# A change to a kernel

A Trainium2 kernel in raw Bass. Each change is traced through the code before it is run; then its result is given, and at the end why.

## The inputs

From the reference program:

~~~python
D_MODEL = 1024
BATCH = 1
SEQ = 512
DEPTH = 2
DEC_BATCH = 8
DEC_SEQ = 8
PAST_LEN = 4096
PAGE_SIZE = 128
N_MIXERS = 2
N_A_LAYERS = (DEPTH + 1) // 2
N_B_LAYERS = DEPTH // 2
CHUNK = 128
A_HEADS = 4
A_WIDTH = 3 * D_MODEL
A_HEAD_DIM = A_WIDTH // A_HEADS
CONV_WIDTH = 3
B_WIDTH = D_MODEL
N_GROUPS = 4
EXPERTS_PER_GROUP = 4
N_EXPERTS = N_GROUPS * EXPERTS_PER_GROUP
TOP_K_INNER = 2
D_EXPERT = D_MODEL // 4
PLE_DIM = 256
LN_EPS = 1e-5
DEEPNORM_ALPHA = (2 * DEPTH) ** 0.25
DEEPNORM_BETA = (8 * DEPTH) ** -0.25
kernel_name = "hybrid_chunkgmlp_shortconv_hmoe_step"
_drawn_inputs = setup_inputs
def setup_inputs(seed: int = 0) -> dict:
    key = jax.random.key(seed)
    ks = jax.random.split(key, 32)
    f32 = jnp.float32
    def nrm(k, shape, scale):
        return jax.random.normal(k, shape, f32) * scale
    return {
        "x_prompt": nrm(ks[0], (BATCH, SEQ, D_MODEL), 1.0),
        "x_sample": nrm(ks[1], (DEC_BATCH, DEC_SEQ, D_MODEL), 1.0),
        "state_conv": nrm(ks[2], (N_B_LAYERS, DEC_BATCH, CONV_WIDTH - 1, B_WIDTH), 1.0),
        "p_prompt": nrm(ks[3], (DEPTH, BATCH, SEQ, PLE_DIM), 1.0),
        "p_sample": nrm(ks[4], (DEPTH, DEC_BATCH, DEC_SEQ, PLE_DIM), 1.0),
        "a_w_in": nrm(ks[5], (N_A_LAYERS, D_MODEL, 2 * A_WIDTH), D_MODEL ** -0.5),
        "a_b_in": nrm(ks[6], (N_A_LAYERS, 2 * A_WIDTH), 0.02),
        "a_ln_g": 1.0 + nrm(ks[7], (N_A_LAYERS, A_WIDTH), 0.05),
        "a_ln_b": nrm(ks[8], (N_A_LAYERS, A_WIDTH), 0.02),
        "a_w_s": nrm(ks[9], (N_A_LAYERS, A_HEADS, CHUNK, CHUNK), 0.5 * CHUNK ** -0.5),
        "a_b_s": 1.0 + nrm(ks[10], (N_A_LAYERS, A_HEADS, CHUNK), 0.1),
        "a_w_out": nrm(ks[11], (N_A_LAYERS, A_WIDTH, D_MODEL), DEEPNORM_BETA * A_WIDTH ** -0.5),
        "b_w_in": nrm(ks[12], (N_B_LAYERS, D_MODEL, 3 * B_WIDTH), D_MODEL ** -0.5),
        "b_conv_w": nrm(ks[13], (N_B_LAYERS, CONV_WIDTH, B_WIDTH), CONV_WIDTH ** -0.5),
        "b_w_out": nrm(ks[14], (N_B_LAYERS, B_WIDTH, D_MODEL), DEEPNORM_BETA * B_WIDTH ** -0.5),
        "ln1_g": 1.0 + nrm(ks[15], (DEPTH, D_MODEL), 0.05),
        "ln1_b": nrm(ks[16], (DEPTH, D_MODEL), 0.02),
        "ln2_g": 1.0 + nrm(ks[17], (DEPTH, D_MODEL), 0.05),
        "ln2_b": nrm(ks[18], (DEPTH, D_MODEL), 0.02),
        "moe_w_group": nrm(ks[19], (DEPTH, D_MODEL, N_GROUPS), D_MODEL ** -0.5),
        "moe_b_group": nrm(ks[20], (DEPTH, N_GROUPS), 0.01),
        "moe_w_expert": nrm(ks[21], (DEPTH, D_MODEL, N_EXPERTS), D_MODEL ** -0.5),
        "moe_b_expert": nrm(ks[22], (DEPTH, N_EXPERTS), 0.01),
        "moe_w_gate_up": nrm(ks[23], (DEPTH, N_EXPERTS, D_MODEL, 2 * D_EXPERT), D_MODEL ** -0.5),
        "moe_w_down": nrm(ks[24], (DEPTH, N_EXPERTS, D_EXPERT, D_MODEL), DEEPNORM_BETA * D_EXPERT ** -0.5),
        "ple_w_gate": nrm(ks[25], (DEPTH, D_MODEL, D_MODEL), D_MODEL ** -0.5),
        "ple_b_gate": nrm(ks[26], (DEPTH, D_MODEL), 0.02),
        "ple_w_proj": nrm(ks[27], (DEPTH, PLE_DIM, D_MODEL), DEEPNORM_BETA * PLE_DIM ** -0.5),
    }
def setup_inputs(seed=0):
    import zlib
    import numpy as np
    out = dict(_drawn_inputs(seed))
    spreads = {}
    factors = {'a_ln_b': 2.884, 'moe_b_group': 24.546, 'moe_b_expert': 20.254, 'ple_b_gate': 8.0}
    for name, (base, spread) in spreads.items():
        noise = np.random.default_rng([zlib.crc32(name.encode()), seed]).standard_normal(out[name].shape)
        drawn = base * np.exp(spread * noise) if base else spread * noise
        out[name] = __import__('jax').numpy.asarray(drawn.astype(out[name].dtype))
    for name, factor in factors.items():
        out[name] = (out[name] * factor).astype(out[name].dtype)
    return out
~~~

## The kernel

This version passes the check below. Parts that the changes do not touch are left out, as marked.

~~~python
import concourse.bass as bass
from concourse import mybir
from contextlib import ExitStack
P = 128
D = 1024
KT = D // P
TP, TS = 512, 64
T = TP + TS
NT = 5
HALF = T // 2
AW = 3072
NH = 4
# ... lines 13 to 19 left out
UNIT = 2048
CAP = 128
OVF = 8
SLOT_TILES = NE + OVF
ROUND = 4
# ... lines 25 to 30 stand in the diff
U_E = [U_P[0] + 4, 0]
EU = 3 * NE
U_G = [U_E[0] + EU, 0]
U_CH = U_G[0] + 4
# ... lines 35 to 46 left out
AHEAD = 3
XB = 2 * NT
class Chain:
    def __init__(self, eng, sem):
        self.eng, self.sem, self.base, self.k, self.it, self.per = eng, sem, 0, 0, 0, 0
    def enter(self, it, per):
        self.base, self.it, self.per, self.k = self.base + self.k, it, per, 0
    def leave(self, n):
        assert self.k == self.per, (self.k, self.per)
        self.base, self.k, self.it, self.per = self.base + self.per * n, 0, 0, 0
    def link(self, ins):
        self.k += 1
        ins.then_inc(self.sem, 1)
        self.eng.wait_ge(self.sem, self.base + self.k + (self.it * self.per if self.per else 0))
def trunk(nc, x_in, outs):
    f32, f32r, i32, u32 = mybir.dt.float32, mybir.dt.float32r, mybir.dt.int32, mybir.dt.uint32
    ACT, ALU, AX = mybir.ActivationFunctionType, mybir.AluOpType, mybir.AxisListType
    ds = bass.ds
    x_prompt = x_in["x_prompt"][0].rearrange("(i p) d -> p i d", p=P)
    x_sample = x_in["x_sample"].rearrange("b s d -> (b s) d")
    w_in = x_in["a_w_in"][0]
# ... lines 68 to 70 left out
    v_dram = nc.dram_tensor("v_scratch", (NT, P, AW), f32).ap()
# ... lines 72 to 80 left out
    def at(name, shape, dt, off):
        return nc.alloc_sbuf_tensor_at(name, shape, dt, offset=off)
    def new(name, shape, dt=f32):
        n = 4
        for s in shape[1:]:
            n *= s
        off = top[0]
        top[0] += (n + 31) // 32 * 32
        return at(name, shape, dt, off)
    NCOL = 128
    XCOLS = KT * T + 64
    raw = new("w_raw", [P, 4, UNIT])
    whi = new("w_hi", [P, 4, UNIT], f32r)
    wlo = new("w_lo", [P, 4, UNIT], f32r)
    XT0 = top[0]
    xT = new("xT", [P, XCOLS])
    XH0 = top[0]
    xhi = new("x_hi", [P, XCOLS], f32r)
    xlo = new("x_lo", [P, XCOLS], f32r)
    XH1 = top[0]
    ident = new("ident", [P, P])
    ones = new("ones", [P, P])
    ones_r = new("ones_r", [P, P], f32r)
    iota = new("iota", [P, P])
    rowval = new("row_value", [P, 2, NT])
    iota_e = new("iota_e", [P, NE])
    below_r = new("below_r", [P, P], f32r)
    earlier = new("earlier_or_equal", [P, 4, 4])
    later = new("later", [P, 4, 4])
    thresholds = new("thresholds", [P, 4])
    ovf_base = new("overflow_base", [P, NE])
    valid = new("valid", [P, NT])
    eps = new("eps", [P, 1])
    cols = new("cols", [P, NCOL])
    WS0 = top[0]
# ... lines 116 to 122 stand in the diff
    idx = new("slot_token", [P, SLOT_TILES], u32)
    row_idx = new("slot_row", [P, SLOT_TILES], u32)
    wtop = new("top_weights", [P, 2, NT])
    n_ovf = new("n_overflow", [1, 1], i32)
    ovf_e = new("overflow_expert", [1, OVF], i32)
    S0 = top[0]
    C_BU, C_BG, C_CW, C_G2, C_B2, C_G1, C_B1 = 0, 24, 40, 64, 80, 96, 112
    xin = at("x_rows_in", [P, NT, D], f32, S0)
    colsrc = at("cols_src", [NCOL, P], f32, S0 + 20480)
    wsrc = at("w_spatial_src", [P, NH, P], f32, S0 + 20992)
# ... lines 133 to 139 stand in the diff
    gb = at("v_ln", [P, 2, 512], f32, S0 + 33280)
    gb0 = at("v_ln0", [P, 2, 512], f32, S0 + 10240)
    conv = at("conv", [P, KT, T], f32, S0 + 23200)
    HP = 2 + TP + RB * (2 + SB)
    cx = at("conv_in", [P, 2, HP], f32, S0 + 18432)
    c_sb = at("c_gate", [P, 2, T], f32, S0)
    past = at("past_src", [RB * 2, D], f32, S0 + 4608)
    pastT = at("pastT", [P, KT, RB * 2], f32, S0 + 8704)
    last_o = at("conv_last_rows", [2 + 2 * RB, D], f32, WS0)
    last = at("conv_last", [P, KT, 2 + 2 * RB], f32, WS0 + 4096)
    ghi = at("g_hi", [P, ROUND, T], f32r, S0)
    glo = at("g_lo", [P, ROUND, T], f32r, S0 + 9216)
    xtok = at("x_tok", [P, NT, D], f32, S0 + 23040)
    ppT = at("ple_projT", [P, KT, T], f32, S0)
    sgm = at("ple_gate", [P, 2, T], f32, S0 + 18432)
    wr = at("w_router", [P, KT, 20], f32, S0 + 43520)
    wb = at("w_router_shift", [P, KT, 20], f32, S0 + 44160)
    gwr = at("w_router_scaled", [P, KT, 40], f32r, S0 + 44800)
    br = at("b_router", [P, 20], f32, S0 + 46080)
    o_sb = at("y_rows", [P, 2, D], f32, S0)
    def xh(name, shape, dt, off):
        n = 4
        for s in shape[1:]:
            n *= s
        assert XH0 + off + n <= XH1, name
        return at(name, shape, dt, XH0 + off)
# ... lines 166 to 172 left out
    def xt(name, shape, dt=f32):
        n = 4
        for s in shape[1:]:
# ... lines 176 to 179 left out
        return at(name, shape, dt, XT0 + off)
# ... lines 181 to 218 left out
    with ctx:
        ps = ctx.enter_context(nc.psum_tensor("ps", [P, 8, 512], f32))
        def sem(name):
            return ctx.enter_context(nc.semaphore(name))
# ... lines 223 to 230 left out
        hi_done, split_done = sem("w_hi_done"), sem("w_split_done")
        eu_used = sem("expert_unit_used")
        mt_done = sem("pair_done")
        ident_ok, xs_sum, xs_scaled = sem("ident_ready"), sem("x_summed"), sem("x_alpha_ready")
        const_ok, cols_ok, ws_t, ws_cp, ws_ok = sem("consts_ready"), sem("cols_ready"), sem("ws_turned"), sem("ws_copied"), sem("ws_ready")
# ... lines 236 to 242 stand in the diff
        pp_done = sem("ple_proj_copied")
        st_ok, sq_ok, rs_ok, nz_ok, ng_ok, nb_ok = sem("stats_ready"), sem("std_ready"), sem("rstd_ready"), sem("normed"), sem("norm_scaled"), sem("norm_done")
        nd_ok, ln_ok = sem("last_norms_done"), sem("ln_params_scaled")
# ... lines 246 to 262 left out
        def tok(i):
            return P if i < NT - 1 else TS
        def w8(w, j, k, c0, n=P):
            return w[:, j, k * 256 + c0:k * 256 + c0 + n]
        def w4(w, j, k, c0, n=P):
            return w[:, j, k * 512 + c0:k * 512 + c0 + n]
        def xk(x, k, c0, n):
            return x[:, k * T + c0:k * T + c0 + n]
# ... lines 271 to 285 left out
        def p_parts(dst, g):
            if g == 2:
                return dst[:, :, TP:], ps[:, 7, 0:2 * TS].rearrange("p (k t) -> p k t", k=2)
            return (dst[:, :, 2 * P * g:2 * P * g + 2 * P].rearrange("p k (i t) -> p i k t", t=P),
# ... lines 290 to 296 left out
        def tiles_through(d):
            if d < U_P[0]:
                r, j = divmod(d - U_A, 4)
# ... lines 300 to 306 left out
        def wait_used(eng, d, it=0, step=0):
            for l in range(DEPTH):
                if U_E[l] + 4 <= d < U_G[l] + 4:
                    eng.wait_ge(eu_used, it * step + (EU * l + d - U_E[l] - 3))
                    return
# ... lines 312 to 323 stand in the diff
            def load_unit(d, j, src, n=UNIT, shape=None, it=None, wait=None):
                if wait is not None:
                    sp.wait_ge(split_done, wait)
                sp.dma_start(raw[:, j, 0:n] if shape is None else raw[:, j, 0:n].rearrange("p (k c) -> p k c", c=shape),
                             src).then_inc(wld[j], 16)
            def cols8(w, c0):
                return w[:, ds(c0, 256)].rearrange("(k p) c -> p k c", p=P)
            def rows4(w, r0, c0):
                return w[ds(r0, 512), c0:c0 + 512].rearrange("(k p) c -> p k c", p=P)
# ... lines 333 to 346 stand in the diff
                for j in range(2):
                    load_unit(0, 2 + j, rows4(w_out, it * 512, 512 * j), shape=512, wait=it * 4 + (U_A + 2 + j - 3))
            for l in range(DEPTH):
                for j in range(4):
                    load_unit(0, j, x_in["ple_w_proj"][l][:, 256 * j:256 * j + 256].rearrange("(k p) c -> p k c", p=P),
                              n=512, shape=256, wait=U_P[l] + j - 3)
                g_src, d_src = x_in["moe_w_gate_up"][l], x_in["moe_w_down"][l]
                def expert_load(e, src, width, it=None):
                    d = U_E[l] + e
                    sp.wait_ge(split_done, d - 3 if it is None else it * 12 + (d - 3))
# ... lines 357 to 366 left out
                with sp.Fori(0, 3) as it:
# ... lines 368 to 373 left out
                with sp.If(n > 0):
                    sp.wait_ge(split_done, U_G[l])
                    def ovf_load(i):
                        e = sp.value_load(ovf_e[0:1, ds(i, 1)], min_val=0, max_val=NE - 1)
                        for a in range(2):
                            sp.dma_start(raw[:, a, :].rearrange("p (k c) -> p k c", c=2 * F),
                                         g_src[ds(e, 1), 512 * a:512 * a + 512, :].rearrange("e (k p) c -> p (e k) c", p=P)).then_inc(ov_ld[l], 16)
                        sp.dma_start(raw[:, 2, :].rearrange("p (k c) -> p k c", c=D),
                                     d_src[ds(e, 1), :, :].rearrange("e (k p) c -> p (e k) c", p=P)).then_inc(ov_ld[l], 16)
                    ovf_load(0)
                    with sp.Fori(1, OVF) as i:
# ... lines 385 to 387 left out
                for j in range(4):
                    load_unit(0, j, cols8(x_in["ple_w_gate"][l], 256 * j), shape=256, wait=U_G[l] + j - 3)
# ... lines 390 to 397 left out
                if l == 0:
                    with sp.Fori(0, 2) as it:
                        for j in range(4):
                            load_unit(0, j, cols8(bw_in, it * 512 + (D * (1 + j % 2) + 256 * (j // 2))), shape=256,
                                      wait=it * 4 + (U_CH + j - 3))
                    with sp.Fori(0, BR) as it:
                        for j in range(2):
                            load_unit(0, j, cols8(bw_in, it * 512 + 256 * j), shape=256, wait=it * 4 + (U_B + j - 3))
                        for j in range(2):
                            load_unit(0, 2 + j, rows4(bw_out, it * 512, 512 * j), shape=512, wait=it * 4 + (U_B + 2 + j - 3))
            for i in range(NT):
                sp.wait_ge(out_cp, i + 1)
                dst = y_prompt[:, i, :] if i < 4 else y_sample
                sp.dma_start(dst, o_sb[0:tok(i), i % 2, :]).then_inc(out_st[i % 2], 16)
# ... lines 412 to 414 left out
        def _(pool):
# ... lines 416 to 420 left out
            pool.dma_start(bvb[:, :], x_in["a_b_in"][0:1, AW:2 * AW].to_broadcast([P, AW])).then_inc(bv_ld, 16)
            pool.memset(xhi[:, KT * T:].bitcast(f32), 0.0)
            pool.memset(xlo[:, KT * T:].bitcast(f32), 0.0)
            ch.link(pool.memset(xT[:, KT * T:], 0.0))
            pool.memset(xin[TS:P, 4, :], 0.0).then_inc(ident_ok, 1)
            pool.wait_ge(ident_ok, 2)
            pool.dma_start(colsrc[0:24, :], x_in["a_b_in"][0, 0:AW].rearrange("(f p) -> f p", p=P)).then_inc(small_ld, 16)
# ... lines 428 to 449 left out
            pool.iota(ovf_base[:, :], pattern=[[-P, NE]], base=NE * CAP - CAP, channel_multiplier=0, allow_small_or_imprecise_dtypes=True)
            pool.iota(iota_e[:, :], pattern=[[P, NE]], base=0, channel_multiplier=0, allow_small_or_imprecise_dtypes=True)
# ... lines 452 to 462 stand in the diff
            def vparams(r, out=gb):
                for n, name in enumerate(("a_ln_g", "a_ln_b")):
                    pool.dma_start(out[:, n, :], x_in[name][0:1, ds(r * 512, 512)].to_broadcast([P, 512])).then_inc(vc_ld, 16)
            def vstate(r):
                pool.dma_start(v_state_p[:, ds(r * 512, 512)], vc[:, 3, :]).then_inc(vstate_st, 16)
                pool.dma_start(v_state_s[:, ds(r * 512, 512)], vc[0:TS, 4, :]).then_inc(vstate_st, 16)
            v_store(0)
            pool.wait_ge(ws_cp, 1)
            pool.affine_select(out=wst[:, :, :], in_=wst[:, :, :], compare_op=ALU.is_ge, fill=0.0, base=0,
                               pattern=[[0, NH], [1, P]], channel_multiplier=-1).then_inc(ws_ok, 1)
            pool.wait_ge(ws_ok, 1)
            for b in range(RB):
                pool.dma_start(wss[SB * b:SB * b + SB, :, SB * b:SB * b + SB], wst[0:SB, :, 0:SB]).then_inc(blk_ld, 16)
# ... lines 476 to 490 stand in the diff
                pool.dma_start(br[:, 0:4], x_in["moe_b_group"][l:l + 1, :].to_broadcast([P, 4])).then_inc(wr_ld, 16)
                pool.dma_start(br[:, 4:20], x_in["moe_b_expert"][l:l + 1, :].to_broadcast([P, 16])).then_inc(wr_ld, 16)
            router_loads(0)
            with pool.Fori(0, AR - 1) as r:
# ... lines 495 to 503 left out
            for l in range(DEPTH):
# ... lines 505 to 508 left out
                pool.dma_start(p_tok[0:TS, 4, :], x_in["p_sample"][l].rearrange("b s d -> (b s) d")).then_inc(p_ld, 16)
# ... lines 510 to 514 left out
                for n, i in enumerate((0, 1, 2, 4)):
# ... lines 516 to 522 left out
                    pool.tensor_tensor(xtok[0:t, i, :], xtok[0:t, i, :], lnp[0:t, 1, :], ALU.add).then_inc(nb_ok, 1)
# ... lines 524 to 561 left out
                for i in range(3, NT):
                    t = tok(i)
                    pool.wait_ge(ym_ok, 2 * l + i - 2)
                    pool.tensor_tensor(xtok[0:t, i, :], xtok[0:t, i, :], yrows(i, t, 0), ALU.add).then_inc(cb_ok, 1)
# ... lines 566 to 574 left out
        def _(act):
            def hi(d, it=0, step=0):
                j = d % 4
                n = 512 if U_P[0] <= d < U_E[0] or U_P[1] <= d < U_E[1] else UNIT
                assert step % 4 == 0
                act.wait_ge(wld[j], it * (4 * step) + loads_of_slot(d))
                wait_used(act, d, it, step)
                act.activation(whi[:, j, 0:n], raw[:, j, 0:n], ACT.Copy).then_inc(hi_done, 1)
            for i in range(NT):
                act.wait_ge(tr_done, TR_IN + i + 1)
                for b in range(2):
                    src = ps[:, turned_bank(TR_IN + i) + b, :].rearrange("p (k t) -> p k t", t=P)[:, :, 0:tok(i)]
                    dst = xhi[:, 0:KT * T].rearrange("p (k t) -> p k t", t=T)[:, 4 * b:4 * b + 4, P * i:P * i + tok(i)]
                    act.activation(dst, src, ACT.Copy).then_inc(xhi_ok, 1)
                if i == 0:
# ... lines 590 to 614 stand in the diff
                for fl in range(ROUND):
                    act.wait_ge(gl_done, it * (ROUND * step) + (ROUND * r + fl - 1)) if (r or step or fl >= 2) else None
                    act.wait_ge(mt_done, it * (12 * step) + (M_A + 12 * r + fl + 1))
                    act.wait_ge(cols_ok, 1)
                    act.activation(halves(gf[:, fl % 2, :]), pair(fl % 2), ACT.Gelu,
                                   bias=cols[:, ds(it * (ROUND * step) + (C_BU + ROUND * r + fl), 1)]).then_inc(u_done, 1)
                    if fl % 2 == 0:
                        split(fl // 2)
                    act.wait_ge(gm_done, it * (ROUND * step) + (ROUND * r + fl + 1))
                    act.activation(ghi[:, fl, :], gf[:, fl % 2, :], ACT.Copy).then_inc(gh_done, 1)
# ... lines 625 to 631 stand in the diff
            a_round(AR - 1, 0, 0, lambda j: hi(U_P[0] - 4 + j + AHEAD) if j < 3 else None)
            act.wait_ge(vstate_st, 32 * AR)
            def norm_tile(l, which, i):
# ... lines 635 to 638 left out
                if which == 0:
                    b = rows_bank(i)
                    dst, src = xtok[0:t, i, :].rearrange("p (b t) -> p b t", b=2), ps[0:t, b:b + 2, :]
                else:
                    dst, src = xtok[0:t, i, :], xtok[0:t, i, :]
                act.activation(dst, src, ACT.Identity, bias=nmr[0:t, i:i + 1], scale=rstd[0:t, i:i + 1]).then_inc(nz_ok, 1)
            for l in range(DEPTH):
                def p_hi(g):
                    act.wait_ge(p_turn, 3 * l + g + 1)
                    dst, src = p_parts(pThi, g)
                    act.activation(dst, src, ACT.Copy).then_inc(ph_ok, 1)
# ... lines 650 to 668 left out
                hi(U_P[l] + 2)
                hi(U_P[l] + 3)
# ... lines 671 to 674 left out
                hi(U_E[l])
                proj_out(2)
                hi(U_E[l] + 1)
# ... lines 678 to 755 left out
                def x_hi(wait_sem, value):
                    act.wait_ge(wait_sem, value)
                    for k in range(KT):
                        if wait_sem is xT_ok:
                            act.wait_ge(xT_ok, value + k)
                        act.activation(xk(xhi, k, 0, T), xk(xT, k, 0, T), ACT.Copy).then_inc(xhi_ok, 1)
                x_hi(xT_ok, KT * l + 1)
                for j in range(4):
                    if U_G[l] + j + AHEAD < U_END:
                        hi(U_G[l] + j + AHEAD)
# ... lines 766 to 772 left out
                if l == 0:
                    act.wait_ge(mt_done, M_G[0] + KT)
                    x_hi(pe_ok, KT)
                    for jj in range(4):
# ... lines 777 to 781 left out
                        hi(U_CH + 2 * jj + AHEAD)
                        hi(U_CH + 2 * jj + 1 + AHEAD)
                    for r in range(BR):
                        for fl in range(ROUND):
# ... lines 786 to 788 left out
                            if r < BR - 1 or fl < 3:
                                hi(U_B + 4 * r + fl + AHEAD)
# ... lines 791 to 802 left out
        def _(dve):
            ch = Chain(dve, dch)
            def lo(d, it=0, step=0):
                j = d % 4
                n = 512 if U_P[0] <= d < U_E[0] or U_P[1] <= d < U_E[1] else UNIT
                dve.wait_ge(hi_done, it * step + (d + 1))
                dve.tensor_tensor(wlo[:, j, 0:n], raw[:, j, 0:n], whi[:, j, 0:n].bitcast(f32), ALU.subtract).then_inc(split_done, 1)
            for i in range(NT):
                for b in range(2):
                    src = ps[:, turned_bank(TR_IN + i) + b, :].rearrange("p (k t) -> p k t", t=P)[:, :, 0:tok(i)]
                    h, low = [x[:, 0:KT * T].rearrange("p (k t) -> p k t", t=T)[:, 4 * b:4 * b + 4, P * i:P * i + tok(i)] for x in (xhi, xlo)]
                    dve.wait_ge(xhi_ok, 2 * i + b + 1)
                    dve.tensor_tensor(low, src, h.bitcast(f32), ALU.subtract).then_inc(xlo_ok, 1)
                if i == 0:
                    lo(0)
            for d in range(1, 4):
                lo(d)
            def x_again():
                dve.wait_ge(xlo_ok, 2 * NT)
                for c in range(4):
                    s = slice(c * 2 * T, (c + 1) * 2 * T)
                    dve.tensor_tensor(xT[:, s], xhi[:, s].bitcast(f32), xlo[:, s].bitcast(f32), ALU.add).then_inc(xs_sum, 1)
            def small_tables():
# ... lines 826 to 829 left out
                dve.wait_ge(ws_ld, 32)
                dve.tensor_copy(bss[:, :, 0:P], bsrc[:, :, :])
                for h in range(NH):
# ... lines 833 to 866 stand in the diff
            dve.tensor_scalar(rstd[:, :], mv[:, :, 1], EPS, None, ALU.add).then_inc(rs_ok, 1)
            dve.wait_ge(sq_ok, 1)
            ch.link(dve.reciprocal(rstd[:, :], rstd[:, :]))
            def v_norm(i, g=gb):
# ... lines 871 to 873 left out
                dve.scalar_tensor_tensor(out=vc[0:t, i, :], in0=vc[0:t, i, :], scalar=rstd[0:t, i:i + 1], in1=g[0:t, 1, :],
                                         op0=ALU.mult, op1=ALU.add).then_inc(vn_ok, 1)
            def gate_product(r, fl, it, step, split):
# ... lines 877 to 881 left out
                dve.tensor_tensor(gf[:, fl % 2, TP:T], gf[:, fl % 2, TP:T], ps[:, b + 1, 0:TS], ALU.mult).then_inc(gm_done, 1)
# ... lines 883 to 888 left out
            def add_out(m0, o0, mo, it=0, step=0):
# ... lines 890 to 892 left out
                x = halves(xk(xT, mo, 0, T))
                dve.tensor_tensor(x, x, pair(mo % 2), ALU.add).then_inc(o_done, 1)
# ... lines 895 to 920 left out
            a_round(0, 0, 0, lambda j: lo(U_A + j + AHEAD))
            with dve.Fori(0, AR - 2) as it:
                ch.enter(it, NT)
                a_round(1, it, 1, lambda j: lo(U_A + 4 + j + AHEAD, it, 4))
            ch.leave(AR - 2)
            router_weights(0)
            a_round(AR - 1, 0, 0, lambda j: lo(U_P[0] - 4 + j + AHEAD), last=True)
# ... lines 928 to 931 left out
                dve.scalar_tensor_tensor(out=nmr[0:t, i:i + 1], in0=mv[0:t, i, 0:1], scalar=-1.0, in1=rstd[0:t, i:i + 1],
                                         op0=ALU.mult, op1=ALU.mult).then_inc(rs_ok, 1)
# ... lines 934 to 940 stand in the diff
                    for h in range(2):
                        ins = dve.bn_stats(vstat[0:t, i, h, :], ps[0:t, b + h, :])
                    ch.link(ins)
                    dve.bn_aggr(mv[0:t, i, :], vstat[0:t, i, 0:2, :].rearrange("p a b -> p (a b)")).then_inc(st_ok, 1)
                def p_low(g):
                    dve.wait_ge(ph_ok, 3 * l + g + 1)
                    dst, src = p_parts(pTlo, g)
                    dve.tensor_tensor(dst, src, p_parts(pThi, g)[0].bitcast(f32), ALU.subtract).then_inc(pl_ok, 1)
# ... lines 949 to 951 left out
                def scale_of(i):
# ... lines 953 to 956 left out
                    dve.tensor_tensor(xtok[0:t, i, :], xtok[0:t, i, :], lnp[0:t, 1, :], ALU.add).then_inc(nd_ok, 1)
                lg20 = lg[:, :, :, :].rearrange("p t g j -> p t (g j)")
                def select(a, b):
# ... lines 960 to 962 left out
                    ch.link(dve.tensor_tensor(lg20[:, a:b, :], raw_lg[:, :, 0:20], bsum[:, :].unsqueeze(1).to_broadcast([P, n, 20]), ALU.add))
                    ch.link(dve.tensor_tensor(lg20[:, a:b, :], lg20[:, a:b, :], raw_lg[:, :, 20:40], ALU.add))
# ... lines 965 to 974 left out
                    ch.link(dve.tensor_reduce(out=rank_c[:, 5 * a:5 * b, :].rearrange("p q j -> p (q j)"),
                                              in_=won.rearrange("p q c i -> p q (c i)"), op=ALU.add, axis=AX.X))
# ... lines 977 to 991 left out
                def slots_of(a, b):
# ... lines 993 to 997 left out
                    for k in range(2):
                        ins = dve.tensor_reduce(out=rk[:, k, a:b], in_=t16[:, k, a:b, :], op=ALU.add, axis=AX.X)
# ... lines 1000 to 1035 left out
                dve.scalar_tensor_tensor(out=idx[:, 0:NE], in0=shift[:, 0:NE], scalar=float(T), in1=row_v, op0=ALU.add, op1=ALU.subtract).then_inc(idx_ok, 1)
                dve.tensor_scalar(row_idx[:, 0:NE], row_v, -1.0, 2.0 * T, ALU.mult, ALU.add).then_inc(row_ok, 1)
# ... lines 1038 to 1099 left out
                with dve.If(n > 0):
# ... lines 1101 to 1132 left out
                    dve.tensor_scalar(row_idx[:, NE:], ovf_v, -1.0, 2.0 * T, ALU.mult, ALU.add).then_inc(o["idxcopied"], 1)
# ... lines 1134 to 1140 left out
                for i in range(NT + 1):
                    if i < NT:
# ... lines 1143 to 1152 left out
                        dve.bn_aggr(mv[0:t, i, :], vstat[0:t, i, 0:2, :].rearrange("p a b -> p (a b)")).then_inc(st_ok, 1)
# ... lines 1154 to 1156 left out
                for k in range(KT):
                    x, c = xk(xT, k, 0, T), KT * l + k
                    dve.tensor_scalar(x, x, cols[:, C_G2 + c:C_G2 + c + 1], cols[:, C_B2 + c:C_B2 + c + 1], ALU.mult, ALU.add).then_inc(xT_ok, 1)
                def x_lo(n):
                    for k in range(KT):
                        dve.wait_ge(xhi_ok, n + k + 1)
                        dve.tensor_tensor(xk(xlo, k, 0, T), xk(xT, k, 0, T), xk(xhi, k, 0, T).bitcast(f32), ALU.subtract).then_inc(xlo_ok, 1)
                x_lo(XB + 2 * KT * l)
                for j in range(4):
                    if U_G[l] + j + AHEAD < U_END:
                        lo(U_G[l] + j + AHEAD)
                    for m in range(2):
# ... lines 1169 to 1171 left out
                        dve.tensor_tensor(xk(xT, mo, 0, T), xk(xT, mo, 0, T), sgm[:, m, :], ALU.add).then_inc(pe_ok, 1)
                if l == 0:
# ... lines 1174 to 1198 left out
                    for jj in range(4):
# ... lines 1200 to 1204 left out
                        lo(U_CH + 2 * jj + 1 + AHEAD)
                    for r in range(BR):
                        for fl in range(ROUND):
# ... lines 1208 to 1211 left out
                            if fl < 3:
                                lo(U_B + 4 * r + fl + AHEAD)
                        if r == BR - 2:
                            router_weights(1)
                        for mo in range(KT if r < BR - 1 else 0):
                            if mo == 6:
                                lo(U_B + 4 * r + 3 + AHEAD)
                            add_out(M_B + 12 * r, O_A + KT * r, mo)
        @block.tensor
        def _(pe):
# ... lines 1222 to 1226 left out
            def turn_cols(n, i):
                b = turned_bank(n)
                for k in range(KT):
                    ins = pe.transpose(ps[:, b + k // 4, (k % 4) * P:(k % 4) * P + P], xk(xT, k, P * i, P), ident[:, :])
                ins.then_inc(tr_done, 1)
            def products(out, terms, opens=True, closes=True):
                for n, (sh, sl, mh, ml) in enumerate(terms):
                    first, final = opens and n == 0, closes and n == len(terms) - 1
                    pe.matmul(out, sh, mh, start=first, stop=False)
                    pe.matmul(out, sh, ml, start=False, stop=False)
                    ins = pe.matmul(out, sl, mh, start=False, stop=final)
                return ins
            def dense_tile(par, j, c0, kn, wview, xh_, xl_, xview, k0=0, k1=None):
                k1 = kn if k1 is None else k1
                for h in range(2):
                    ins = products(ps[:, 2 * par + h, 0:HALF],
                                   [(wview(whi, j, k, c0), wview(wlo, j, k, c0), xview(xh_, k, h), xview(xl_, k, h)) for k in range(k0, k1)],
                                   k0 == 0, k1 == kn)
                return ins
            def xview(x, k, h):
                return xk(x, k, HALF * h, HALF)
            def first_tile(x0):
                for k in range(KT):
                    pe.wait_ge(xlo_ok, x0 + k + 1)
                    ins = dense_tile(0, 0, 0, KT, w8, xhi, xlo, xview, k, k + 1)
# ... lines 1252 to 1262 left out
            def small_turns():
                pe.wait_ge(xlo_ok, 2 * NT)
                pe.wait_ge(small_ld, 112)
                pe.wait_ge(ws_ld, 32)
                pe.transpose(ps[:, 4, 0:NCOL], colsrc[:, :], ident[0:NCOL, 0:NCOL])
# ... lines 1268 to 1293 stand in the diff
            pe.wait_ge(blk_ld, 16 * RB)
            def spatial(r, fl, it, step):
                q = it * (ROUND * step) + (ROUND * r + fl)
# ... lines 1297 to 1303 left out
                row = bsx[:, ds(h, 1), 0:P].to_broadcast([P, 4, P])
                row_s = bsx[:, ds(h, 1), P:].to_broadcast([P, 2, TS])
                w_s = wss[:, ds(h, 1), :].to_broadcast([TS, 2, TS])
                out_s = ps[:, b + 1, 0:2 * TS].rearrange("p (c t) -> p c t", t=TS)
                pe.matmul(ps[:, b, :].rearrange("p (c t) -> p c t", t=P), ones_r[:, :], row, start=True, stop=False)
                pe.matmul(out_s, ones_r[:, :], row_s, start=True, stop=False)
                for c in range(4):
                    pe.matmul(ps[:, b, P * c:P * c + P], vc[:, c, P * fl:P * fl + P], wst[:, ds(h, 1), :].rearrange("p a t -> p (a t)"),
                              start=False, stop=(c == 3))
                pe.matmul(out_s, vc[0:TS, 4, P * fl:P * fl + P], w_s, start=False, stop=True).then_inc(sg_done, 1)
            def a_round(r, it, step, last=False):
                def u_tile(fl):
                    if fl % 2 == 0:
                        pe.wait_ge(split_done, it * (4 * step) + (U_A + 4 * r + fl // 2 + 1))
# ... lines 1318 to 1321 left out
                    dense_tile(fl % 2, fl // 2, P * (fl % 2), KT, w8, xhi, xlo, xview).then_inc(mt_done, 1)
# ... lines 1323 to 1330 left out
                if last:
                    out_rows(0, ROUND * (r + 1), u_done, ROUND * (r + 1), U_A + 4 * r + 2)
                else:
                    out_tiles(it * (ROUND * step) + ROUND * (r + 1), u_done, it * (ROUND * step) + ROUND * (r + 1),
                              it * (KT * step) + KT * r, it * (4 * step) + (U_A + 4 * r + 2))
            def out_tiles(gl_n, pair_sem, pair_n, o0, d):
                pe.wait_ge(gl_done, gl_n - 1)
                pe.wait_ge(split_done, d + 1)
                for mo in range(2):
                    pe.wait_ge(pair_sem, pair_n + (mo - 1))
                    dense_tile(mo, 2, P * mo, ROUND, w4, ghi, glo, gview, 0, ROUND - 1)
                pe.wait_ge(gl_done, gl_n)
                for mo in range(2):
                    dense_tile(mo, 2, P * mo, ROUND, w4, ghi, glo, gview, ROUND - 1, ROUND).then_inc(mt_done, 1)
                for mo in range(2, KT):
                    if mo == 4:
                        pe.wait_ge(split_done, d + 2)
                    pe.wait_ge(o_done, o0 + (mo - 1))
                    dense_tile(mo % 2, 2 + mo // 4, P * (mo % 4), ROUND, w4, ghi, glo, gview).then_inc(mt_done, 1)
            def out_rows(l, gl_n, pair_sem, pair_n, d):
                o_all = (O_A, O_B)[l]
                def row_turns(i):
                    if i >= 2:
                        pe.wait_ge(nz_ok, 2 * NT * l + i - 1)
                    for k in range(KT):
                        pe.matmul(ps[0:tok(i), rows_bank(i) + k // 4, (k % 4) * P:(k % 4) * P + P], xk(xT, k, P * i, tok(i)), ident[:, :],
# ... lines 1357 to 1406 left out
                pe.wait_ge(split_done, d + 1)
                row_products(0, 0, range(ROUND - 1))
                pe.wait_ge(split_done, d + 2)
# ... lines 1410 to 1460 left out
            def proj(l, mo):
                if mo % 2 == 0:
                    pe.wait_ge(split_done, U_P[l] + mo // 2 + 1)
                if mo >= 2:
                    pe.wait_ge(pp_done, KT * l + mo - 1)
                dense_tile(mo % 2, mo // 2, P * (mo % 2), 2, w8, pThi, pTlo, gview).then_inc(mt_done, 1)
# ... lines 1467 to 1470 left out
            for l in range(DEPTH):
# ... lines 1472 to 1480 left out
                def gate_up(s, it=0, step=0):
# ... lines 1482 to 1485 left out
                    for a in range(2):
                        e = gu_unit(s) + a
                        pe.wait_ge(split_done, it * (3 * step) + (U_E[l] + e + 1))
# ... lines 1489 to 1495 left out
                def down(s, it=0, step=0):
# ... lines 1497 to 1501 left out
                    pe.wait_ge(split_done, it * (3 * step) + (U_E[l] + e + 1))
# ... lines 1503 to 1577 left out
                for mo in range(KT):
                    if mo % 2 == 0:
                        pe.wait_ge(split_done, U_G[l] + mo // 2 + 1)
                    if mo >= 2:
                        pe.wait_ge(sg_ok, KT * l + mo - 1)
                    if mo:
                        dense_tile(mo % 2, mo // 2, P * (mo % 2), KT, w8, xhi, xlo, xview).then_inc(mt_done, 1)
                    else:
                        first_tile(XB + 2 * KT * l)
                if l == 0:
# ... lines 1588 to 1591 left out
                    for jj in range(4):
                        for part in range(2):
                            pe.wait_ge(split_done, U_CH + 2 * jj + part + 1)
                            for m in range(2):
# ... lines 1596 to 1601 left out
                                if jj or part or m:
                                    dense_tile(m, (2 * jj + part) % 4, P * m, KT, w8, xhi, xlo, xview).then_inc(mt_done, 1)
                                else:
                                    first_tile(XB + KT)
                    for r in range(BR):
                        for fl in range(ROUND):
                            if fl % 2 == 0:
                                pe.wait_ge(split_done, U_B + 4 * r + fl // 2 + 1)
# ... lines 1610 to 1615 left out
                            dense_tile(fl % 2, fl // 2, P * (fl % 2), KT, w8, xhi, xlo, xview).then_inc(mt_done, 1)
# ... lines 1617 to 1639 left out
    arrays, ins, outs = {}, {}, []
# ... lines 1641 to 1643 left out
        ins[name] = nc.dram_tensor(f"in_{name}", a.shape, _mybir.dt.from_np(a.dtype), kind="ExternalInput").ap()
    for i, (shape, dtype) in enumerate(_OUTS):
# ... lines 1646 to 1649 left out
~~~

## The check

Each version is built for the chip and then run in the instruction-level simulator with its race detector on. The run must end, and the outputs must be finite and agree with the reference within bounds. A version can fail by a data race, a semaphore race, a deadlock, NaN or inf, wrong values, a read of memory that it has not written, or a refusal by the build. The simulator fills memory that was never written with NaN and refuses most reads of bytes that still belong to an earlier tile.

## Change 1, to the kernel above

~~~diff
--- before.py
+++ after.py
@@ -25,6 +25,7 @@
 AR = AW // P // ROUND
 BR = KT // ROUND
 VU = AW // 256
+VP = VU // 2
 U_V = 0
 U_A = U_V + VU
 U_P = [U_A + 4 * AR, 0]
@@ -116,7 +117,7 @@
     wst = new("w_spatial", [P, NH, P])
     wss = new("w_spatial_s", [TS, NH, TS])
     bsx = new("b_spatial", [P, NH, P + TS], f32r)
-    vstat = new("v_stats", [P, NT, VU, 6])
+    vstat = new("v_stats", [P, NT, VP, 6])
     mv = new("mean_var", [P, NT, 2])
     rstd = new("rstd", [P, NT])
     nmr = new("neg_mean_rstd", [P, NT])
@@ -133,7 +134,7 @@
     bsrc = at("b_spatial_src", [1, NH, P], f32, S0 + 23040)
     bss = at("b_spatial_all", [1, NH, P + TS], f32, S0 + 25088)
     bsl = at("b_spatial_low", [1, NH, P + TS], f32r, S0 + 28160)
-    vst = at("v_stage", [P, 2, NT, 256], f32, S0)
+    vst = at("v_stage", [P, NT, 512], f32, S0)
     bvb = at("v_bias", [P, AW], f32, S0 + 33280)
     gf = at("g_full", [P, 2, T], f32, S0 + 18432)
     vc = at("v_cols", [P, NT, 512], f32, S0 + 23040)
@@ -236,7 +237,7 @@
         bs_ok, bsh_ok, bsl_ok, ones_ok = sem("bias_spread"), sem("bias_high"), sem("bias_low"), sem("ones_ready")
         tr_done, tr_free = sem("turned"), sem("turned_free")
         xT_ok, xhi_ok, xlo_ok = sem("xT_ready"), sem("xhi_ready"), sem("xlo_ready")
-        vps_done, vz_done, vg_done, vs_done, v_st = sem("v_product"), sem("v_biased"), sem("v_gelu"), sem("v_stats_done"), [sem("v_stored0"), sem("v_stored1")]
+        vps_done, vz_done, vg_done, vs_done, v_st = sem("v_product"), sem("v_biased"), sem("v_gelu"), sem("v_stats_done"), [sem("v_stored"), sem("v_sample_stored")]
         vn_ok, vstate_st, sg_done, gm_done = sem("v_normed"), sem("v_state_stored"), sem("gate_product"), sem("g_done")
         u_done, gh_done, gl_done = sem("u_done"), sem("g_hi_done"), sem("g_lo_done")
         o_done = sem("out_added")
@@ -312,12 +313,12 @@
             if d - 4 >= U_A:
                 eng.wait_ge(mt_done, it * (3 * step) + tiles_through(d - 4))
             elif d >= 4:
-                eng.wait_ge(vps_done, it * (NT * step) + NT * (d - 3))
+                eng.wait_ge(vps_done, it * (NT * step // 2) + NT * (d // 2 - 1))
         TR_IN = 0
         TR_N2 = [NT, NT * 2]
         TR_OUT = NT * 3
         TF_N2 = [0, NT]
-        V_DONE = NT * VU
+        V_DONE = NT * VP
         @block.sync
         def _(sp):
             nc.allow_non_contiguous_dma(reason="rows of weight units")
@@ -333,14 +334,19 @@
             def load_x(i):
                 src = x_prompt[:, i, :] if i < NT - 1 else x_sample
                 sp.dma_start(xin[0:tok(i), i, :], src).then_inc(x_ld[i], 16)
-            for i in range(NT):
+            def rows4d(w, r0, c):
+                return w[r0:r0 + 512, ds(c, 512)].rearrange("(k p) c -> p k c", p=P)
+            load_x(0)
+            load_unit(0, 0, rows4(w_in, 0, AW), shape=512)
+            load_x(1)
+            load_unit(1, 1, rows4(w_in, 512, AW), shape=512)
+            for i in range(2, NT):
                 load_x(i)
-                if i in (0, 2, 4):
-                    load_unit(i // 2, i // 2, cols8(w_in, AW + 256 * (i // 2)), shape=256)
-            load_unit(3, 3, cols8(w_in, AW + 256 * 3), shape=256)
+            for j in range(2, 4):
+                load_unit(j, j, rows4(w_in, 512 * (j % 2), AW + 512), shape=512)
             with sp.Fori(1, VU // 4) as it:
                 for j in range(4):
-                    load_unit(0, j, cols8(w_in, it * 1024 + (AW + 256 * j)), shape=256, wait=it * 4 + (U_V + j - 3))
+                    load_unit(0, j, rows4d(w_in, 512 * (j % 2), it * 1024 + (AW + 512 * (j // 2))), shape=512, wait=it * 4 + (U_V + j - 3))
             with sp.Fori(0, AR) as it:
                 for j in range(2):
                     load_unit(0, j, cols8(w_in, it * 512 + 256 * j), shape=256, wait=it * 4 + (U_A + j - 3))
@@ -452,11 +458,10 @@
             ch.link(pool.iota(rowval[:, :, :], pattern=[[-T, 2], [-P, NT]], base=2 * T, channel_multiplier=-1, allow_small_or_imprecise_dtypes=True))
             pool.memset(valid[TS:P, 4:5], 0.0).then_inc(const_ok, 1)
             def v_store(it):
-                for j in range(2):
-                    pool.wait_ge(vg_done, it * (2 * NT) + NT * (j + 1))
-                    dst = v_dram[:, :, ds(it * 512 + 256 * j, 256)]
-                    pool.dma_start(dst[0:4].rearrange("i p c -> p i c"), vst[:, j, 0:4, :]).then_inc(v_st[j], 16)
-                    pool.dma_start(dst[4, 0:TS, :], vst[0:TS, j, 4, :]).then_inc(v_st[j], 16)
+                pool.wait_ge(vg_done, it * NT + NT)
+                dst = v_dram[:, :, ds(it * 512, 512)]
+                pool.dma_start(dst[0:4].rearrange("i p c -> p i c"), vst[:, 0:4, :]).then_inc(v_st[0], 16)
+                pool.dma_start(dst[4, 0:TS, :], vst[0:TS, 4, :]).then_inc(v_st[1], 16)
             def vrows(r):
                 pool.dma_start(vc[:, 0:4, :], v_dram[0:4, :, ds(r * 512, 512)].rearrange("i p c -> p i c")).then_inc(vc_ld, 16)
                 pool.dma_start(vc[0:TS, 4, :], v_dram[4, 0:TS, ds(r * 512, 512)]).then_inc(vc_ld, 16)
@@ -476,15 +481,15 @@
             pool.wait_ge(bsl_ok, 1)
             pool.dma_start(bsx[1:2, :, :], bsl[:, :, :]).then_inc(bsl_ld, 16)
             pool.wait_ge(bsl_ld, 16)
-            pool.wait_ge(v_st[0], 32)
-            pool.wait_ge(v_st[1], 32)
+            pool.wait_ge(v_st[0], 16)
+            pool.wait_ge(v_st[1], 16)
             vrows(0)
             pool.wait_ge(tr_done, NT)
             vparams(0, gb0)
-            with pool.Fori(1, VU // 2) as it:
+            with pool.Fori(1, VP) as it:
                 v_store(it)
-            pool.wait_ge(v_st[0], VU // 2 * 32)
-            pool.wait_ge(v_st[1], VU // 2 * 32)
+            pool.wait_ge(v_st[0], VP * 16)
+            pool.wait_ge(v_st[1], VP * 16)
             def router_loads(l):
                 pool.dma_start(wr[:, :, 0:4], x_in["moe_w_group"][l].rearrange("(k p) c -> p k c", p=P)).then_inc(wr_ld, 16)
                 pool.dma_start(wr[:, :, 4:20], x_in["moe_w_expert"][l].rearrange("(k p) c -> p k c", p=P)).then_inc(wr_ld, 16)
@@ -590,25 +595,24 @@
                     hi(0)
             for d in range(1, 4):
                 hi(d)
-            def v_unit(n, it=0, step=0):
+            def v_pair(n, it=0, step=0):
                 for i in range(NT):
                     act.wait_ge(vz_done, it * (NT * step) + (NT * n + i + 1))
-                    act.activation(vst[:, n % 2, i, :], vst[:, n % 2, i, :], ACT.Gelu).then_inc(vg_done, 1)
-                    if i == 1 and n + AHEAD >= 4:
-                        hi(n + AHEAD, it, step)
-            v_unit(0)
+                    act.activation(vst[:, i, :], vst[:, i, :], ACT.Gelu).then_inc(vg_done, 1)
+                    if n >= 1 or step:
+                        if i in (1, 3):
+                            hi(2 * n + 2 + i // 2, it, 2 * step)
+            v_pair(0)
             act.wait_ge(xs_sum, 4)
             act.activation(xT[:, 0:KT * T], xT[:, 0:KT * T], ACT.Copy, scale=ALPHA).then_inc(xs_scaled, 1)
             act.wait_ge(bs_ok, 1)
             act.activation(bsx[0:1, :, :], bss[:, :, :], ACT.Copy).then_inc(bsh_ok, 1)
             act.wait_ge(const_ok, 1)
             act.activation(ones_r[:, :], ones[:, :], ACT.Copy).then_inc(ones_ok, 1)
-            v_unit(1)
-            with act.Fori(0, (VU - 4) // 4) as it:
-                for j in range(4):
-                    v_unit(2 + j, it, 4)
-            for n in (VU - 2, VU - 1):
-                v_unit(n)
+            with act.Fori(0, VP // 2 - 1) as it:
+                for j in range(2):
+                    v_pair(1 + j, it, 2)
+            v_pair(VP - 1)
             act.wait_ge(rs_ok, 1)
             act.activation(rstd[:, :], rstd[:, :], ACT.Sqrt).then_inc(sq_ok, 1)
             def a_round(r, it, step, split):
@@ -625,7 +629,7 @@
                 split(2)
                 split(3)
             for j in range(2):
-                act.wait_ge(v_st[j], VU // 2 * 32)
+                act.wait_ge(v_st[j], VP * 16)
             a_round(0, 0, 0, lambda j: hi(U_A + j + AHEAD))
             with act.Fori(0, AR - 2) as it:
                 a_round(1, it, 1, lambda j: hi(U_A + 4 + j + AHEAD, it, 4))
@@ -833,34 +837,32 @@
                     ins = dve.tensor_copy(bss[:, h, P:].rearrange("o (b t) -> o b t", t=SB),
                                           bsrc[:, h, 0:SB].unsqueeze(1).to_broadcast([1, RB, SB]))
                 ins.then_inc(bs_ok, 1)
-            def v_stats(n, j, it, step, i):
+            def v_stats(n, it, step, i):
                 dve.wait_ge(vg_done, it * (NT * step) + (NT * n + i + 1))
-                dve.bn_stats(vstat[:, i, ds(it * step + n, 1), :].rearrange("p a b -> p (a b)"), vst[:, j % 2, i, :]).then_inc(vs_done, 1)
-            def v_unit(n, j, it=0, step=0):
-                if n >= 2 or step:
-                    dve.wait_ge(v_st[j % 2], it * (16 * step) + (n // 2) * 32)
+                dve.bn_stats(vstat[:, i, ds(it * step + n, 1), :].rearrange("p a b -> p (a b)"), vst[:, i, :]).then_inc(vs_done, 1)
+            def v_pair(n, it=0, step=0):
                 for i in range(NT):
+                    if i in (0, 4) and (n >= 1 or step):
+                        dve.wait_ge(v_st[i // 4], it * (16 * step) + n * 16)
                     dve.wait_ge(vps_done, it * (NT * step) + (NT * n + i + 1))
-                    dve.tensor_tensor(vst[:, j % 2, i, :], ps[:, (NT * n + i) % 4, 0:256],
-                                      bvb[:, ds(it * (256 * step) + 256 * n, 256)], ALU.add).then_inc(vz_done, 1)
-                    if i == 2 and n + AHEAD >= 4:
-                        lo(n + AHEAD, it, step)
+                    dve.tensor_tensor(vst[:, i, :], ps[:, (NT * n + i) % 4, :],
+                                      bvb[:, ds(it * (512 * step) + 512 * n, 512)], ALU.add).then_inc(vz_done, 1)
+                    if i in (2, 4) and (n >= 1 or step):
+                        lo(2 * n + 2 + i // 2 - 1, it, 2 * step)
                     if i >= 1:
-                        v_stats(n, j, it, step, i - 1)
-                v_stats(n, j, it, step, NT - 1)
+                        v_stats(n, it, step, i - 1)
+                v_stats(n, it, step, NT - 1)
             dve.wait_ge(bv_ld, 16)
-            v_unit(0, 0)
+            v_pair(0)
             x_again()
             small_tables()
-            v_unit(1, 1)
             dve.wait_ge(bsh_ok, 1)
             dve.tensor_tensor(bsl[:, :, :], bss[:, :, :], bsx[0:1, :, :].bitcast(f32), ALU.subtract).then_inc(bsl_ok, 1)
-            with dve.Fori(0, (VU - 4) // 4) as it:
-                for j in range(4):
-                    v_unit(2 + j, j, it, 4)
-            for n in (VU - 2, VU - 1):
-                v_unit(n, n)
-            dve.wait_ge(vs_done, NT * VU)
+            with dve.Fori(0, VP // 2 - 1) as it:
+                for j in range(2):
+                    v_pair(1 + j, it, 2)
+            v_pair(VP - 1)
+            dve.wait_ge(vs_done, NT * VP)
             for i in range(NT):
                 ins = dve.bn_aggr(mv[:, i, :], vstat[:, i, :, :].rearrange("p a b -> p (a b)"))
             ch.link(ins)
@@ -934,7 +936,7 @@
             for l in range(DEPTH):
                 n1 = 2 * NT * l
                 if l:
-                    dve.wait_ge(vs_done, NT * VU)
+                    dve.wait_ge(vs_done, NT * VP)
                 def stats_of(i):
                     t, b = tok(i), rows_bank(i)
                     dve.wait_ge(mt_done, rows_done(l, i))
@@ -1268,26 +1270,29 @@
                 for h in range(NH):
                     ins = pe.transpose(ps[:, 5, h * P:h * P + P], wsrc[:, h, :], ident[:, :])
                 ins.then_inc(ws_t, 1)
-            def v_unit(n, j, it=0, step=0):
-                pe.wait_ge(split_done, it * step + (n + 1))
+            def v_pair(n, it=0, step=0):
                 for i in range(NT):
-                    if n == 0:
+                    if n == 0 and step == 0:
                         if i + 2 < NT:
                             input_turn(i + 2)
                         pe.wait_ge(xlo_ok, 2 * (i + 1))
                     q = NT * n + i
                     if q >= 4 or step:
                         pe.wait_ge(vz_done, it * (NT * step) + (q - 3))
-                    products(ps[:, q % 4, 0:256],
-                             [(xk(xhi, k, P * i, P), xk(xlo, k, P * i, P), w8(whi, j, k, 0, 256), w8(wlo, j, k, 0, 256))
-                              for k in range(KT)]).then_inc(vps_done, 1)
-            v_unit(0, 0)
+                    for a in range(2):
+                        j = 2 * (n % 2) + a
+                        if i == 0:
+                            pe.wait_ge(split_done, it * (2 * step) + (2 * n + a + 1))
+                        ins = products(ps[:, q % 4, :],
+                                       [(xk(xhi, 4 * a + k, P * i, P), xk(xlo, 4 * a + k, P * i, P), w4(whi, j, k, 0, 512), w4(wlo, j, k, 0, 512))
+                                        for k in range(4)], a == 0, a == 1)
+                    ins.then_inc(vps_done, 1)
+            v_pair(0)
             small_turns()
-            for n in range(1, 4):
-                v_unit(n, n)
-            with pe.Fori(0, VU // 4 - 1) as it:
-                for j in range(4):
-                    v_unit(4 + j, j, it, 4)
+            v_pair(1)
+            with pe.Fori(0, VP // 2 - 1) as it:
+                for j in range(2):
+                    v_pair(2 + j, it, 2)
             pe.wait_ge(vz_done, V_DONE)
             pe.wait_ge(bsl_ld, 16)
             pe.wait_ge(ones_ok, 1)
~~~

### Trace

1. The hunks in order.
 - Constants: `VP = VU // 2`, with VU = 3072/256 = 12, so VP = 6.
 - `vstat` becomes [P, 5, 6, 6].
 - `vst` becomes [P, 5, 512] at S0.
 - Two `v_st` semaphores get new meanings: prompt store and sample store.
 - `wait_used` and `V_DONE`: the `vps_done` thresholds and the `vz_done` total.
 - SP: loads of weight units 0 to 11 become four k-blocks by 512 columns.
 - Pool: one store pair per 512 columns, with its waits.
 - ACT: `v_unit` becomes `v_pair`, carrying Gelu and `hi` calls; the `v_st` wait becomes `VP * 16`.
 - DVE: `v_stats` and `v_pair`, carrying `lo` calls; `vs_done` totals.
 - PE: `v_pair` with two half contractions per PSUM bank.

2. Space and shapes. `vst` takes 5*512*4 = 10240 bytes, the same as 2*5*256*4, and ends where `gb0` starts (S0 + 10240). `vstat` shrinks from 1440 to 720 bytes. The product output is 512 fp32, exactly one 2 KiB bank. Nothing grows.

3. Weight layout. Do two units make one pair? Units 0 and 1 hold rows 0 to 511 and 512 to 1023 at column AW. Units 2 and 3 hold the same rows at AW+512. The loop at `it`=1, j=0..3 loads columns AW+1024 and AW+1536. At `it`=2 it loads AW+2048 and AW+2560. PE pair n reads slots `2 * (n % 2) + a` with x block `4 * a + k`, which agrees with `w4`. Each SP reload waits for split_done >= d-3, so unit d-4 has left `raw`. The layout closes.

4. PE accumulation. `products(..., a == 0, a == 1)` gives start only on the first of 24 matmuls in the bank and stop on the last. Nothing else opens a group in that bank in between, since q%4 is fixed for both halves. The Trainium skill's PSUM page says that the first matmul clears the bits for the bank and later ones add, which is what this does. For q=4, bank 0 waits vz_done >= 1. In the loop at `it`=0, n=2, i=0: q=10, wait vz_done >= 7, so bias add 6 (bank 2) is complete. Closed.

5. PE split waits. Pair n half a needs split_done >= 2n+a+1. The loop with n=2, `it`=1 (pair 4) gives 4+4+a+1 = 9+a, so units 8 and 9. The last pair, 5, needs 12. Trip count VP//2-1 = 2 covers pairs 2 to 5, after 0 and 1 directly.

6. Reuse of split slots. `wait_used` for d=4: vps_done >= 5*(2-1) = 5, pair 0 finished, which held units 0 and 1. d=7: 5*2 = 10, pair 1. With step 4 it adds 5*4//2 = 10 per trip, two pairs. d=15: 5*6 = 30, pair 5. Correct for each unit.

7. Stage reuse. DVE pair n waits v_st[0] >= 16n before i=0 and v_st[1] >= 16n before i=4. One DMA of +16 goes to each semaphore per pair, so both thresholds name completed stores. In the loop, `it`=1, n=1 gives 32+16 = 48 for pair 3. Pool waits vg_done >= 5(it+1) before the stores. Does the store race with the statistics read? Both are reads, and each tile's next bias add comes behind a DVE wait for `vg_done`, which ACT raises after its `vz_done` wait for a bias add later than that tile's `v_stats`. Closed. The final 96 = 6*16 on both semaphores also agrees.

8. The unit sequence of the splits. Are all units from 0 upwards still made once? ACT does `hi(0)` to `hi(3)` up front. In `v_pair`, `hi(2 * n + 2 + i // 2, ...)` for i=1 and 3: pair 1 makes 4, 5; pair 2 makes 6, 7; loop trip `it`=1 makes 8, 9 and 10, 11; `v_pair(5)` makes 12, 13. DVE has `lo(2 * n + 2 + i // 2 - 1, ...)` for i=2 and 4: the same numbers, ending with 12 and 13 in pair 5.

9. What follows. U_A = 12 and AHEAD = 3, so ACT's `a_round(0, 0, 0, lambda j: hi(U_A + j + AHEAD))` starts at 15 and makes 15 to 18. DVE's `lo(U_A + j + AHEAD)` does the same. Between pair 5 and that call ACT has only the Sqrt, the round definition and the `v_st` waits; DVE's printed tail has the statistics. Unit 14 is made by nobody. The removed form had `hi(n + AHEAD)` for n = 1..11, thus 4..14, so one unit was lost on each engine.

10. Is 14 needed? SP loads it as `load_unit(0, 2 + j, rows4(w_out, ...))`, j=0, slot 2. PE's round 0 goes to `out_tiles(..., U_A + 4 * r + 2)` with d=14 and waits split_done >= 15. The value after pair 5 is 14 (units 0 to 13). The fifteenth increment has to come from `lo(15)`, which has `dve.wait_ge(hi_done, it * step + (d + 1))`, hi_done >= 16. ACT has made 14, then `hi(15)` makes 15. The sixteenth is `hi(16)`, called from `split(1)` at fl=2.

11. Can ACT reach `hi(16)`? At fl=0 it calls `split(0)`, then waits gm_done >= 1, and at fl=1 gm_done >= 2, increments that DVE issues from `gate_product`. The place of DVE's split inside that function is left out. If `lo(15)` stands ahead of either product, DVE waits for hi_done 16 while ACT waits for gm_done: a cycle in round 0. If it stands later, ACT goes on and the counts stay one short.

12. The later case followed through. Every `lo(d)` needs hi_done >= d+1 while ACT's count after `hi(d)` is only d. DVE thus always needs one ACT split beyond its own. For the last unit, U_END-1, `x >= U_END` on hi_done can never be met, since ACT gives U_END-1 in all. PE's final gate tiles wait on split_done for that unit. So the cycle closes at the end at the latest. Slot 2 would also hold unit 10's split when PE wanted unit 14, but the earlier waits decide.

13. Weighing. Layout, banks, staging and stores hold. The missing unit 14 leaves `hi_done` and `split_done` permanently one short on every schedule, probably stopping in round 0. Wrong weights would need the run to end, which it cannot. The forecast is a hang.

Verdict before the run: it deadlocks (chance of passing: 3 in 100).

### Result

The version deadlocked.

~~~text
DeadlockException: Deadlock detected!
simulate(): machine quiescent with 48 timeline(s) still parked — deadlock:
  core 0 I-11007: parked on SemWait { wait: SyncWait { sync_type: semaphore, id: 130, ant_name: Some("w_split_done"), wait_mode: sem_ge_reg, wait_value: None, wait_reg: Some("SP_tmp_181") }, receive_overhead_ns: 0 }
  core 0 I-1496: parked on SemWait { wait: SyncWait { sync_type: semaphore, id: 145, ant_name: Some("turned"), wait_mode: sem_ge_imm, wait_value: Some(4), wait_reg: None }, receive_overhead_ns: 8 }
  core 0 I-2766: parked on SemWait { wait: SyncWait { sync_type: semaphore, id: 148, ant_name: Some("xhi_ready"), wait_mode: sem_ge_imm, wait_value: Some(7), wait_reg: None }, receive_overhead_ns: 7 }
[cut]
~~~

## Trying a fix

ACT is parked on `turned` >= 4 and DVE on `xhi_ready` >= 7, both at input tile i=3. PE issues `input_turn(3)` only at i=1 of `v_pair(0)`. Its tile 0 now contracts over units 0 and 1, so half a=1 waits split_done >= 2. `lo(1)` stands after DVE's loop over all tiles: a cycle. The half contraction set it off. Units 0 and 1 must both be split at i == 0. Further slips: unit 14 is never split (step 9); a place after the last pair keeps the order. A two-pair trip holds 10 tiles, and 10 % 4 is 2, so `% 4` repeats banks: PE's pair 3 starts in bank 3, DVE reads from bank 1. Unrolling both engines restores true tile numbers.

~~~diff
--- before.py
+++ after.py
@@ -594,5 +594,6 @@
                 if i == 0:
                     hi(0)
-            for d in range(1, 4):
+                    hi(1)
+            for d in range(2, 4):
                 hi(d)
             def v_pair(n, it=0, step=0):
@@ -614,4 +615,5 @@
                     v_pair(1 + j, it, 2)
             v_pair(VP - 1)
+            hi(U_A + 2)
             act.wait_ge(rs_ok, 1)
             act.activation(rstd[:, :], rstd[:, :], ACT.Sqrt).then_inc(sq_ok, 1)
@@ -820,5 +822,6 @@
                 if i == 0:
                     lo(0)
-            for d in range(1, 4):
+                    lo(1)
+            for d in range(2, 4):
                 lo(d)
             def x_again():
@@ -859,8 +862,7 @@
             dve.wait_ge(bsh_ok, 1)
             dve.tensor_tensor(bsl[:, :, :], bss[:, :, :], bsx[0:1, :, :].bitcast(f32), ALU.subtract).then_inc(bsl_ok, 1)
-            with dve.Fori(0, VP // 2 - 1) as it:
-                for j in range(2):
-                    v_pair(1 + j, it, 2)
-            v_pair(VP - 1)
+            for n in range(1, VP):
+                v_pair(n)
+            lo(U_A + 2)
             dve.wait_ge(vs_done, NT * VP)
             for i in range(NT):
@@ -1291,7 +1293,6 @@
             small_turns()
             v_pair(1)
-            with pe.Fori(0, VP // 2 - 1) as it:
-                for j in range(2):
-                    v_pair(2 + j, it, 2)
+            for n in range(2, VP):
+                v_pair(n)
             pe.wait_ge(vz_done, V_DONE)
             pe.wait_ge(bsl_ld, 16)
~~~

Both first units are split before tile 1 is awaited, so PE reaches the later turns. Units then run 0 to 14, and `a_round` starts at 15. With unrolled pairs PE and DVE name the same bank, and vz_done >= q-3 covers its last reader. The main risk is a left-out line that still counts `vg_done` or `vps_done` by the old unit, or an overlap in left-out code. The longer instruction streams seem harmless, so a pass is likely. Chance of passing: 86 in 100.

The patched version failed with a data race.

~~~text
RaceCondition: Serialization hazard (Pool instruction with Q7 core 0 writing SBUF partitions 64-79 then Pool instruction with Q7 core 4 writing SBUF partitions 64-79): the earlier instruction is Pool instruction #37 and engine Pool is only synchronized with Pool instructions through #36 when the current instruction issues; two Q7 cores both reading, or both writing, the same 16 SBUF partitions at the same time can corrupt data and hang the Pool engine (seen on trn2 hardware). Make the Pool engine wait for the earlier instruction's completion before it issues the current one.
Earlier instruction:
I-891 :  PL Memset wait:S[pool_chain]>=5 out=[dt.float32@valid_66_set+324:[[5, 64], [1, 1]]] mode=Const constant=0  update:S[consts_ready]++1
Current instruction:
[cut]
~~~

### A second try, on top of the first

The deadlock is gone; a race that it hid now shows. Pool instruction #37 is `pool.memset(valid[TS:P, 4:5], 0.0)`: its operand starts at partition 64, so core 0 writes 64-79. The next Pool compute printed is `affine_select` on all of `wst`, where core 4 writes 64-79; the cut line very likely names it. Both old and new code order them only through `v_store(0)`. The old one waited vg_done >= 10, and ACT passed `act.wait_ge(const_ok, 1)` before the last five. Change 1 lowered that to 5, all of them `v_pair(0)`'s, ahead of ACT's wait; `ws_cp` evidently does not cover it. Pool can wait for the memset's own increment of `const_ok`, "consts_ready", before the select. A higher `vg_done` inside `v_store(0)` could not do: pair 1 needs the first stores.

~~~diff
--- before.py
+++ after.py
@@ -473,4 +473,5 @@
                 pool.dma_start(v_state_s[:, ds(r * 512, 512)], vc[0:TS, 4, :]).then_inc(vstate_st, 16)
             v_store(0)
+            pool.wait_ge(const_ok, 1)
             pool.wait_ge(ws_cp, 1)
             pool.affine_select(out=wst[:, :, :], in_=wst[:, :, :], compare_op=ALU.is_ge, fill=0.0, base=0,
~~~

The wait names the memset's completion, which nothing later on Pool feeds, so it cannot block. The other uses that the old threshold shielded keep their own waits: `vrows(0)` follows `bsl_ok`, and `gb0` follows the turns. What remains is a further ordering lost in left-out lines, or an earlier increment of `const_ok` there, though ACT's wait for 1 speaks against it. The values after the unrolled pairs are also unseen so far. A pass is likely. Chance of passing: 85 in 100.

The patched version passed the check.

The last run confirms that the deadlock and the Pool race are gone, and with them the outputs agree with the reference; the patched version was not run on a chip. The patch cures the faults. It gives up the run-time loops over pairs on DVE and PE, while ACT keeps its own. Neither the unrolling nor the split of unit 14 was tested alone. In the first try "must both be split at i == 0" is too strict: by the printed lines, splitting unit 1 on both engines anywhere ahead of their waits for tile 3 breaks the cycle. In the second try "Both old and new code order them only through `v_store(0)`" is false for the new code: its count of 5 comes ahead of ACT's wait for `const_ok`, so `v_store(0)` does not order them. `pool.wait_ge(ws_cp, 1)` also stands between the two instructions. Its producer is in left-out lines, but the message shows that in the new code it does not cover the memset either. The message's current instruction is cut; that it is the `affine_select` is inferred from the printed Pool order, and the run that passed agrees.

## Why change 1 failed

For the deadlock the deciding rule is in the code: an engine stops at its own wait, and no increment can come from behind it. The old `v_unit(0, 0)` needed only the first split, and unit 1 was asked for after all the input turns. A chip would hang as well, since the waits are the kernel's own; not run.

For the race the Trainium skill's page "GPSIMD Engine Reference" gives the mechanism: a Pool instruction does not hold back the next one, and each core starts its share when its own previous share is finished. The message gives the hazard: two cores that write the same 16 partitions at the same time. The message names two cores because cores are counted from the operand's start partition. Pool must therefore wait, directly or by way of another engine, for the first instruction's completion. Before the change the count of ten Gelu results supplied it by way of ACT, although that wait was written for the stores.

The trace in hindsight. The trace reached a deadlock by a wrong first cause. The steps that bear on it most are 8 to 10: unit 14 is split by nobody. That count recounts correctly (old units 4 to 14, new 4 to 13), and the patched version adds `hi(U_A + 2)` and `lo(U_A + 2)`. It was a real second hang, never reached in the first run.

Step 13 is false in "probably stopping in round 0": PE stops in pair 0, at `i` = 0, a = 1. Step 5 computed this threshold but did not set it against `input_turn(i + 2)`, and step 8 took `hi(0)` to `hi(3)` as simply "up front". Step 11 rested on DVE's left-out split placement, which no run settles.

Step 4's "Closed" and step 13's claim that the banks hold are false by the printed code. Step 4 checked a single tile of PE's loop, the first of pair 2, and did not set PE's bank against DVE's for the later pairs. The bank index `(NT * n + i) % 4` is fixed when the code is built. Pair 5 differs as pair 3 does: bank 3 for PE, bank 1 for DVE. The old step of four units advanced the tile number by 20, so the banks agreed. No run showed this fault; the patched version removes it by unrolling.

Step 7 checked Pool's new `vg_done` count for the stores alone. It did not ask what else the old count had ordered on Pool, and so missed the race that the second run showed. The weight layout and the staging, as steps 3 and 7 have them, agree with the last run.

To carry over. When a change makes the first loop trip wait for a second unit, find where that unit's producer stands on each engine, and check that none of them waits for work that the consumer issues only after the new wait. When it lowers a count, look for what else the old count ordered.
